# A change to a kernel

A Trainium2 kernel in raw Bass. Each change is traced through the code before it is run; then its result is given, and at the end why.

## The inputs

From the reference program:

~~~python
D_MODEL = 1024
BATCH = 1
SEQ = 256
DEPTH = 1
DA_HEADS = 4
DA_HD = 64
DA_WIDTH = DA_HEADS * 2 * DA_HD
ML_HEADS = 4
ML_HD = 128
ML_WIDTH = ML_HEADS * ML_HD
CONV_W = 4
CHUNK = 64
Q_BLOCK = 128
N_GROUPS = 4
EXPERTS_PER_GROUP = 8
TOP_K = 2
D_EXPERT = 256
EPS = 1e-6
IN_SIZES = (DA_WIDTH, DA_WIDTH, DA_WIDTH,
            2 * ML_WIDTH, ML_WIDTH, ML_WIDTH,
            2 * ML_HEADS,
            D_MODEL, D_MODEL)
N_IN = sum(IN_SIZES)
kernel_name = 'hybrid_diffattn_mlstm_hmoe_adaln'
_drawn_inputs = setup_inputs
def setup_inputs(seed: int = 0) -> dict:
    key = jax.random.key(seed)
    ks = jax.random.split(key, 32)
    L, D, G, E, F = DEPTH, D_MODEL, N_GROUPS, EXPERTS_PER_GROUP, D_EXPERT
    nrm = lambda k, shape, s: jax.random.normal(k, shape, jnp.float32) * s
    f_bias = jnp.broadcast_to(jnp.linspace(3.0, 6.0, ML_HEADS, dtype=jnp.float32), (L, ML_HEADS))
    b_if = jnp.concatenate([nrm(ks[5], (L, ML_HEADS), 0.1),
                            f_bias + nrm(ks[6], (L, ML_HEADS), 0.1)], axis=-1)
    return {
        'x': nrm(ks[0], (BATCH, SEQ, D), 1.0),
        'c': nrm(ks[1], (BATCH, D), 1.0),
        'w_ada': nrm(ks[2], (L, D, 6 * D), 0.5 * D ** -0.5),
        'b_ada': nrm(ks[3], (L, 6 * D), 0.01),
        'norm1': 1.0 + nrm(ks[4], (L, D), 0.02),
        'w_in': nrm(ks[7], (L, D, N_IN), D ** -0.5),
        'b_if': b_if,
        'conv_w': nrm(ks[8], (L, CONV_W, 2 * ML_WIDTH), CONV_W ** -0.5),
        'conv_b': nrm(ks[9], (L, 2 * ML_WIDTH), 0.01),
        'lam_q1': nrm(ks[10], (L, DA_HD), 0.1),
        'lam_k1': nrm(ks[11], (L, DA_HD), 0.1),
        'lam_q2': nrm(ks[12], (L, DA_HD), 0.1),
        'lam_k2': nrm(ks[13], (L, DA_HD), 0.1),
        'diff_norm': 1.0 + nrm(ks[14], (L, 2 * DA_HD), 0.02),
        'mlstm_norm': 1.0 + nrm(ks[15], (L, ML_HD), 0.02),
        'w_br_a': nrm(ks[16], (L, DA_WIDTH, D), DA_WIDTH ** -0.5),
        'w_br_m': nrm(ks[17], (L, ML_WIDTH, D), ML_WIDTH ** -0.5),
        'w_out': nrm(ks[18], (L, D, D), D ** -0.5),
        'norm2': 1.0 + nrm(ks[19], (L, D), 0.02),
        'w_rg': nrm(ks[20], (L, D, G), D ** -0.5),
        'b_rg': nrm(ks[21], (L, G), 0.01),
        'w_re': nrm(ks[22], (L, D, G * E), D ** -0.5),
        'b_re': nrm(ks[23], (L, G * E), 0.01),
        'w_e1': nrm(ks[24], (L, G, E, D, F), D ** -0.5),
        'w_e3': nrm(ks[25], (L, G, E, D, F), D ** -0.5),
        'w_e2': nrm(ks[26], (L, G, E, F, D), F ** -0.5),
        'norm_f': 1.0 + nrm(ks[27], (D,), 0.02),
    }
def setup_inputs(seed=0):
    import zlib
    import numpy as np
    out = dict(_drawn_inputs(seed))
    spreads = {}
    factors = {'b_ada': 4.398,
     'norm1': 6.064,
     'conv_b': 64.0,
     'lam_q1': 8.0,
     'lam_q2': 4.417,
     'diff_norm': 8.0,
     'mlstm_norm': 8.0,
     'norm2': 4.487,
     'b_rg': 8.0,
     'b_re': 8.0,
     'norm_f': 9.676}
    for name, (base, spread) in spreads.items():
        noise = np.random.default_rng([zlib.crc32(name.encode()), seed]).standard_normal(out[name].shape)
        drawn = base * np.exp(spread * noise) if base else spread * noise
        out[name] = __import__('jax').numpy.asarray(drawn.astype(out[name].dtype))
    for name, factor in factors.items():
        out[name] = (out[name] * factor).astype(out[name].dtype)
    return out
~~~

## The kernel

This version passes the check below. Parts that the changes do not touch are left out, as marked.

~~~python
from contextlib import ExitStack
import numpy as np
import concourse.bass as bass
from concourse import mybir
F32 = mybir.dt.float32
F32R = mybir.dt.float32r
I32 = mybir.dt.int32
U32 = mybir.dt.uint32
ALU = mybir.AluOpType
ACT = mybir.ActivationFunctionType
AX = mybir.AxisListType
P = 128
D, T = 1024, 256
KD, TT = D // P, T // P
HEADS, DA_HD = 4, 64
EPS = 1e-6
G, E, F = 4, 8, 256
NE = G * E
QUAD = 4
NQ = NE // QUAD
CAP = P // QUAD
# ... lines 22 to 26 left out
SLOTS = RING + HI + 1
UNIT = 2048
PART = 512
FIRST = 1536
ROWS, NROWS = {}, 0
for _name, _n in (("c", 8), ("norm1", 8), ("norm2", 8), ("b_ada", 48), ("conv_w", 32),
                  ("conv_b", 8), ("diff_norm", 1), ("mlstm_norm", 1)):
    ROWS[_name] = (NROWS, NROWS + _n)
# ... lines 35 to 58 stand in the diff
UP_UNITS = 8
QU = len(QUAD_UNITS)
# ... lines 61 to 63 left out
assert LOOP * QU % YSLOTS == 0 and NQ % LOOP == 0
TURNS = LOOP * QU // YSLOTS
# ... lines 66 to 77 stand in the diff
HT, QKT, GM, MQK, LATE, X_HOME, XN_HOME, ATT, OG = range(SLOTS, SLOTS + 9)
MOD_HOME = (RING - 2, RING - 1, GM, MQK, X_HOME, XN_HOME, ATT, QKT)
def place(n):
    kind, k = UNITS[n]
    if kind == "mod":
# ... lines 83 to 97 stand in the diff
                      ("b_r", (G + NE,)), ("w_r", (KD, G + NE)), ("slot", (TT, QUAD, CAP)), ("iota8", (TT, 8))):
    CONSTS[_name] = (NCONST, _shape)
    NCONST += int(np.prod(_shape))
NFRONT = CONSTS["alibi"][0]
def constants(inputs):
    out = np.zeros((P, NCONST), np.float32)
    def put(name, value):
        c0, shape = CONSTS[name]
        out[:, c0:c0 + int(np.prod(shape))] = np.broadcast_to(value, (P,) + shape).reshape(P, -1)
    i = np.arange(P)
    rows = [np.asarray(inputs[name], np.float32).reshape(-1, P) for name in ROWS]
# ... lines 109 to 115 left out
    w_r = np.concatenate([np.asarray(inputs["w_rg"])[0], np.asarray(inputs["w_re"])[0]], axis=1)
# ... lines 117 to 128 left out
def layouts(inputs):
    def rows(w, c0, n):
        k = w.shape[0] // P
        return w[:, c0:c0 + n].reshape(k, P, n).transpose(1, 0, 2).reshape(P, k * n)
    x, w_ada, w_in = inputs["x"][0], inputs["w_ada"][0], inputs["w_in"][0]
    src = {"in": (w_in, 256), "br_a": (inputs["w_br_a"][0], 512), "br_m": (inputs["w_br_m"][0], 512),
           "out": (inputs["w_out"][0], 256)}
# ... lines 136 to 143 stand in the diff
    out = {name: w.transpose(0, 2, 1, 3).reshape(NE, P, UNIT) for name, w in experts.items()}
    out["xT"] = x.T.reshape(KD, P, T).transpose(1, 0, 2).reshape(P, KD * T)
    out["x"] = x.reshape(TT, P, D).transpose(1, 0, 2).reshape(P, TT * D)
    out["mod"] = w_ada[:, 0:2 * D].T.reshape(2, KD, P, D).transpose(1, 2, 0, 3).reshape(KD, P, UNIT)
# ... lines 148 to 154 stand in the diff
    with ExitStack() as ctx:
        def sb(name, shape, dt=F32):
            return ctx.enter_context(nc.sbuf_tensor(name, [P] + list(shape), dt))
        def sem(name):
            return ctx.enter_context(nc.semaphore(name))
# ... lines 160 to 172 left out
        gm, merged_lo = both("gm", [KD, T])
# ... lines 174 to 177 left out
        o_att = sb("o_att", [4096])
# ... lines 179 to 187 left out
        ga = gm
        gm2 = mqk
        sc = att[:].rearrange("p (h c n) -> p h c n", h=HEADS, c=2)
        rest = raw[:].rearrange("p k n -> p (k n)")
# ... lines 192 to 194 left out
        gt1b = att[:, 0:1024]
        gt2b = att[:, 1024:2048]
        nfb = att[:, 2048:3072]
        yT, yT_hi = qkT, raw_r[:, :, 0:T]
        hT_hi = his_r[:, HI, :].rearrange("p (k n) -> p k n", k=KD)
# ... lines 200 to 206 stand in the diff
        pgate = spare[:, 256:512].rearrange("p (t e n) -> p t e n", t=TT, e=QUAD)
# ... lines 208 to 213 left out
        def K(name):
            c0, shape = CONSTS[name]
# ... lines 216 to 221 left out
        ident, ones, cols, w_r, b_r, lamv = K("ident"), K("ones"), K("cols"), K("w_r"), K("b_r"), K("lam")
# ... lines 223 to 225 left out
        def col(name, i=0, n=1):
            r0 = ROWS[name][0]
            return cols[:, r0 + i:r0 + i + n]
        small_at, small = [0], {}
        def S(name, n=1):
            if name not in small:
                small[name] = (small_at[0], n)
                small_at[0] += n
            a, n = small[name]
            return sm[:, a:a + n]
# ... lines 236 to 248 left out
        cs_b = ctx.enter_context(nc.psum_tensor("cs_b", [P, D], F32))
        bank += [cs_b[:, 0:512], cs_b[:, 512:1024]]
        bank_full = [sem(f"bank_full{i}") for i in range(8)]
        bank_free = [sem(f"bank_free{i}") for i in range(8)]
        def pb(job):
            return bank[BANK[job]]
        def full(job):
            return bank_full[BANK[job]], TURN[job] + 1
        def free(job):
            return bank_free[BANK[job]], TURN[job] + 1
        def filled(ins, job):
            ins.then_inc(bank_full[BANK[job]], 1)
        def release(ins, job):
# ... lines 262 to 269 stand in the diff
        names = ["sq", "std", "xn_r", "cs_r", "cols_r", "mod1", "mod_h", "gates", "gexp", "gln", "grows", "conv_out",
                 "mqk_r", "smax", "pexp", "a_r", "emn", "warg", "wexp", "pv", "h_sq", "var2", "std2", "hn_r", "var3", "std3",
                 "mod2", "wr_r", "merged", "lexp", "lam_e", "x2", "sq2", "var4", "std4", "x2n", "lg_r",
# ... lines 273 to 279 stand in the diff
            return place(n) if n < NPRE else ORDER[(n - NPRE) % XSLOTS]
        def landed_value(n):
            return 16 * sum(slot_of(m) == slot_of(n) for m in range(n + 1))
        def landed_total(i):
            return 16 * sum(slot_of(m) == i for m in range(NPRE + NU))
        def slot(i):
            if i < RING:
                return ring[:, i, :]
            if i < SLOTS:
                return his[:, i - RING, :]
            if i == LATE:
                return late[:, 0:UNIT]
            if i == OG:
                return o_att[:, 0:UNIT]
            if i == ATT:
                return att[:, 0:UNIT]
            return {HT: hT, QKT: qkT, GM: gm, MQK: mqk, X_HOME: x, XN_HOME: xn}[i][:].rearrange("p a n -> p (a n)")
        def unit(n, k):
            return slot(slot_of(n)).rearrange("p (k n) -> p k n", k=k)
        def hi(d):
            return his_r[:, d % HI, :]
        def spent(n):
# ... lines 302 to 307 stand in the diff
        def lows(d):
            return sum(w // PART for w in WIDTH[:d + 1])
        block = ctx.enter_context(nc.Block())
        @block.sync
        def _(sp):
            sp.dma_start(const[:, 0:NFRONT], t["const"][:, 0:NFRONT]).then_inc(const_in, 16)
            for i in range(2):
                sp.dma_start(hT[:, 4 * i:4 * i + 4, :].rearrange("p k n -> p (k n)"), t["xT"][:, 1024 * i:1024 * i + 1024]
                             ).then_inc((xT0_in, xT1_in)[i], 16)
            for n, (kind, k) in enumerate(UNITS):
                i = slot_of(n)
                held = [m for m in range(n) if slot_of(m) == i]
                if held:
                    sp.wait_ge(*spent(held[-1]))
                if kind == "block":
                    sp.dma_start(slot(i)[:, 0:FIRST], t["block"][k]).then_inc(landed[i], 16)
                    continue
                sp.dma_start(slot(i), t["mod"][k] if kind == "mod" else t["rest"][n - NFIRST]).then_inc(landed[i], 16)
                if n == NFIRST + 1:
                    sp.dma_start(const[:, NFRONT:NCONST], t["const"][:, NFRONT:NCONST]).then_inc(const2_in, 16)
                if n == NFIRST + 8:
                    sp.wait_ge(s["mod1"], MOD_HOME.index(X_HOME) + 1)
                    sp.dma_start(x[:].rearrange("p a n -> p (a n)"), t["x"]).then_inc(x_in, 16)
            def load(i, q, u):
# ... lines 332 to 334 left out
                sp.dma_start(slot(i), expert).then_inc(landed[i], 16)
# ... lines 336 to 341 stand in the diff
                    sp.wait_ge(s["x2n"], TT)
                    sp.wait_ge(s["y_set"], 1)
                else:
                    sp.wait_ge(*full(job))
                load(slot_of(NPRE + m), m // QU, m % QU)
            for m in range(XSLOTS, NU):
                sp.wait_ge(used, m - XSLOTS + 1)
                load(slot_of(NPRE + m), m // QU, m % QU)
            sp.wait_ge(s["flag_r"], 1)
            over = sp.value_load(flag[0:1, 0:1], min_val=0, max_val=1)
            with sp.If(over > 0):
                sp.wait_ge(used, NU)
                with sp.Fori(1, PASSES) as p:
                    with sp.Fori(0, NQ // LOOP) as r:
                        for m in range(LOOP * QU):
                            sp.wait_ge(used, (p * (NQ // LOOP) + r) * (LOOP * QU) + (m - YSLOTS + 1))
                            load(ORDER[m % YSLOTS], r * LOOP + m // QU, m % QU)
            for tt in range(TT):
                for c in range(2):
                    sl = slice(512 * c, 512 * c + 512)
# ... lines 362 to 365 left out
        def _(pool):
            pool.wait_ge(*full("ss"))
            pool.memset(vaug[:, :, :, P:P + 1], 1.0).then_inc(s["pads"], 1)
            for d, n in enumerate(DENSE):
                pool.wait_ge(s["w_hi"], d + 1)
                for c in range(0, WIDTH[d], PART):
                    sl = slice(c, c + PART)
# ... lines 373 to 375 left out
        def _(act):
            chain = [0]
            def link(ins):
                chain[0] += 1
                ins.then_inc(act_chain, 1)
                act.wait_ge(act_chain, chain[0])
# ... lines 382 to 419 left out
            def tap(i):
# ... lines 421 to 438 left out
            def values(i):
                act.wait_ge(s["pads"], 1)
                act.wait_ge(*full(f"mv{i}"))
                release(act.activation(vaug[:, :, 2 * i:2 * i + 2, 0:P],
                                       pb(f"mv{i}")[:].rearrange("p (t h n) -> p t h n", t=2, h=2), ACT.Copy), f"mv{i}")
# ... lines 444 to 473 left out
            act.wait_ge(*free("cols"))
            act.activation(S("emn", 8), S("ccol", 16)[:, 8:16], ACT.Exp).then_inc(s["emn"], 1)
            for h in range(HEADS):
                if h % 2:
                    act.wait_ge(*free(f"Mb{h // 2}"))
# ... lines 479 to 487 left out
            for i in range(4):
# ... lines 489 to 496 stand in the diff
                    ins = act.activation(o[:, tt, h * P:(h + 1) * P], pb(f"o{tt}")[:, h * P:(h + 1) * P], ACT.Square,
                                         accum_out=S("ms2", 8)[:, tt * 4 + h:tt * 4 + h + 1])
# ... lines 499 to 501 left out
            for i in range(4):
                act.wait_ge(*full(f"ga{i}"))
# ... lines 504 to 506 left out
            for h in range(HEADS):
                act.wait_ge(*free(f"num{h}"))
# ... lines 509 to 518 left out
            for i in range(2):
                act.wait_ge(*full(f"yaT{i}"))
                for dst in (yT, yT_hi):
                    ins = act.activation(dst[:, 2 * i:2 * i + 2, :], pb(f"yaT{i}")[:].rearrange("p (a n) -> p a n", a=2),
                                         ACT.Identity, scale=S("dgain", 1), bias=0.0)
# ... lines 524 to 530 stand in the diff
                release(act.activation(gm2[:, 2 * i:2 * i + 2, :], pb(f"gm{i}")[:].rearrange("p (a n) -> p a n", a=2),
                                       ACT.Sigmoid), f"gm{i}")
                split(23 + i)
            for i in range(2):
                act.wait_ge(*full(f"ymT{i}"))
# ... lines 536 to 541 left out
            for i in range(4):
                act.wait_ge(s["merged"], i + 1)
                act.activation(merged_hi[:, 2 * i:2 * i + 2, :], ga[:, 2 * i:2 * i + 2, :], ACT.Copy).then_inc(s["m_hi"], 1)
# ... lines 545 to 615 left out
        def _(dve):
            chain = [0]
            def link(ins):
                chain[0] += 1
                ins.then_inc(dve_chain, 1)
                dve.wait_ge(dve_chain, chain[0])
# ... lines 622 to 645 stand in the diff
                dve.wait_ge(landed[slot_of(n)], landed_value(n))
                w = slot(slot_of(n))[:, a * D:(a + 1) * D]
# ... lines 648 to 650 left out
            def modulated_low(k):
                dve.wait_ge(s["h_hi"], k + 1)
                dve.wait_ge(s["h_t"], k + 1)
                dve.tensor_tensor(hT_lo[:, k, :], tbuf[:, k % 2, :], hT_hi[:, k, :].bitcast(F32),
                                  ALU.subtract).then_inc(s["h_lo"], 1)
            def normalize(i):
                two = hT[:, 2 * i:2 * i + 2, :]
                dve.tensor_tensor(two, two, r1b.unsqueeze(1).to_broadcast([P, 2, T]), ALU.mult).then_inc(s["xn_r"], 1)
            dve.wait_ge(const_in, 16)
            dve.tensor_scalar(S("dgain", 1), col("diff_norm"), 1.0 - LAMBDA_INIT, None, ALU.mult)
            dve.scalar_tensor_tensor(out=S("nb", KD), in0=col("b_ada", 8, 8), scalar=1.0, in1=col("norm1", 0, 8),
                                     op0=ALU.add, op1=ALU.mult).then_inc(s["cols_r"], 1)
            dve.wait_ge(s["if_hi"], 1)
            dve.tensor_tensor(w_if_r[:, :, 8:16], K("w_if"), w_if_r[:, :, 0:8].bitcast(F32),
                              ALU.subtract).then_inc(s["if_hi"], 1)
            dve.wait_ge(xT1_in, 16)
            dve.tensor_tensor(squares[:, 6:8, :], hT[:, 6:8, :], hT[:, 6:8, :], ALU.mult).then_inc(s["sq_d"], 1)
            dve.wait_ge(*full("ss"))
# ... lines 669 to 672 left out
            dve.wait_ge(*full("cs0"))
            dve.wait_ge(*full("cs1"))
            modulation(0, 0)
            modulation(0, 1)
            for k in range(KD):
# ... lines 678 to 680 left out
                    modulation(k + 1, 0)
# ... lines 682 to 689 stand in the diff
                dve.wait_ge(*full(f"v{tt}"))
                release(dve.tensor_copy(v[:, tt, :], pb(f"v{tt}")[:]), f"v{tt}")
            dve.wait_ge(const2_in, 16)
# ... lines 693 to 696 left out
            B2, A2 = S("B2", KD), S("A2", KD)
            def gate_inputs():
                dve.wait_ge(*full("ifT"))
                release(dve.tensor_copy(grow[0:4, 0:2, :], pb("ifT")[0:4, :].rearrange("p (a n) -> p a n", a=2)), "ifT")
                dve.wait_ge(*free("ifT"))
# ... lines 702 to 723 left out
            def sums(h):
# ... lines 725 to 752 left out
            sums(0)
            sums(1)
# ... lines 755 to 767 stand in the diff
                job = f"Mb{h // 2}"
                dve.wait_ge(*full(job))
# ... lines 770 to 772 left out
                if h % 2:
                    release(ins, job)
                else:
# ... lines 776 to 786 stand in the diff
            link(dve.reciprocal(S("r2", 8), S("std2", 8)))
            for tt in range(TT):
                release(dve.tensor_tensor(o[:, tt, :].rearrange("p (h n) -> p h n", h=4),
# ... lines 790 to 800 stand in the diff
                dve.wait_ge(*full(job))
                release(dve.scalar_tensor_tensor(out=wts[h], in0=pb(job)[:, 0:384], scalar=P ** -0.5,
                                                 in1=wts[h], op0=ALU.mult, op1=ALU.mult), job)
            def hidden(h):
                job = f"num{h}"
                dve.wait_ge(*full(job))
# ... lines 807 to 813 left out
                for tt in range(TT):
                    ins = dve.scalar_tensor_tensor(out=osig[:, tt, h * P:(h + 1) * P], in0=nd[:, tt, 0:P],
# ... lines 816 to 823 stand in the diff
            decay(2)
            hidden(1)
# ... lines 826 to 833 stand in the diff
                view = osig[:, tt, :].rearrange("p (h n) -> p h n", h=4)
                dve.tensor_tensor(view, view, S("r3", 8)[:, 4 * tt:4 * tt + 4].unsqueeze(2).to_broadcast([P, 4, P]),
                                  ALU.mult).then_inc(s["hn_r"], 1)
            def y_low(name, i):
                dve.wait_ge(*free(f"y{name}T{i}"))
# ... lines 839 to 852 stand in the diff
                dve.tensor_tensor(merged_lo[:, two, :], ga[:, two, :], merged_hi[:, two, :].bitcast(F32),
                                  ALU.subtract).then_inc(s["m_lo"], 1)
            for i in range(4):
                job, view, va = f"brm{i}", gm2[:, 2 * i:2 * i + 2, :], ga[:, 2 * i:2 * i + 2, :]
                dve.wait_ge(*free(f"gm{i}"))
                dve.wait_ge(*full(job))
                release(dve.tensor_tensor(view, pb(job)[:].rearrange("p (a n) -> p a n", a=2), view, ALU.mult), job)
                dve.wait_ge(*free(job))
# ... lines 861 to 864 left out
            def residual(i):
                if i == 0:
                    dve.wait_ge(x_in, 16)
                dve.wait_ge(*full(f"wo{i}"))
# ... lines 869 to 872 left out
                release(dve.tensor_tensor(tv, pb(f"wo{i}")[:].rearrange("p (t n) -> p t n", t=2), g, ALU.mult), f"wo{i}")
# ... lines 874 to 880 stand in the diff
            dve.memset(outs2, 0.0).then_inc(s["o_dve"], 1)
# ... lines 882 to 884 left out
            dve.tensor_scalar(S("var4", TT), S("ms4s", TT), 1.0 / D, EPS, ALU.mult, ALU.add).then_inc(s["var4"], 1)
            dve.wait_ge(s["std4"], 1)
            own(dve.reciprocal(S("r4", TT), S("std4", TT)), "r4", 1)
            lg, g8 = R("lg", TT, 36), R("g8", TT, 8)
            link(dve.memset(g8, -3.0e38))
            dve.wait_ge(*full("lg"))
            release(dve.tensor_tensor(lg, pb("lg")[:, 0:72].rearrange("p (t n) -> p t n", t=2),
                                      S("r4", TT).unsqueeze(2).to_broadcast([P, TT, 36]), ALU.mult), "lg")
            dve.wait_ge(*free("lg"))
# ... lines 894 to 929 left out
            NX = NE + QUAD
            gate, rank = R("gate", TT, NX), R("rank", TT, NX)
            dve.wait_ge(*full("rank"))
            link(dve.scalar_tensor_tensor(out=rank[:, :, 0:NE], in0=pb("rank")[:, 0:2 * NE].rearrange("p (t n) -> p t n", t=2),
                                          scalar=1.0, in1=mask, op0=ALU.add, op1=ALU.mult))
            link(dve.tensor_scalar(rank[:, :, 0:NE], rank[:, :, 0:NE], -1.0, None, ALU.add))
# ... lines 936 to 942 stand in the diff
            link(dve.tensor_scalar(den, R("e2", TT), 1.0, None, ALU.add))
# ... lines 944 to 964 left out
                dve.tensor_tensor(pone[:], K("slot"), rank[:, :, at].unsqueeze(3).to_broadcast([P, TT, QUAD, CAP]),
                                  ALU.is_equal).then_inc(s["moe_chain"], 1)
# ... lines 967 to 969 left out
            def quad(q, it, b):
# ... lines 971 to 981 left out
                for c in range(2):
                    sl = slice(512 * c, 512 * c + 512)
# ... lines 984 to 1001 left out
            dve.wait_ge(nf_in, 16)
            for tt in range(TT):
# ... lines 1004 to 1007 left out
                dve.scalar_tensor_tensor(out=v5, in0=S("ms5", 4)[:, 2 * tt + 1:2 * tt + 2], scalar=1.0 / D, in1=m5,
                                         op0=ALU.mult, op1=ALU.add).then_inc(s["var5"], 1)
                dve.wait_ge(s["std5"], tt + 1)
                link(dve.reciprocal(r5, S("std5", TT)[:, tt:tt + 1]))
                for c in range(2):
                    sl = slice(512 * c, 512 * c + 512)
                    dve.scalar_tensor_tensor(out=x[:, tt, sl], in0=y_banks[2 * tt + c][:], scalar=r5, in1=nfb[:, sl],
# ... lines 1015 to 1061 stand in the diff
            def product(out, a, b, nk):
# ... lines 1063 to 1117 left out
            for k in range(KD):
# ... lines 1119 to 1123 left out
                pe.wait_ge(s["h_lo"], k + 1)
                first_pass(k, w_hi, hT_lo[:, k, :], False, False)
                pe.wait_ge(s["w_lo"], lows(k))
# ... lines 1127 to 1133 stand in the diff
                pe.matmul(ps[0:16, 0:T], w_if_r[:, k, :], hT_hi[:, k, :], start=(k == 0), stop=False, skip_group_check=True)
            for k in range(KD):
# ... lines 1136 to 1145 left out
            for h in range(HEADS):
                proj_T(f"ml{h}", hsrc, next_dense(8))
                if h == 0:
                    for i in range(4):
                        pe.wait_ge(*free(f"qk{i}"))
                scores(h)
            ps = take("ifT")
            pe.wait_ge(*free("if"))
            for g in range(2):
                ins = pe.matmul(ps[0:4, g * T:(g + 1) * T], K("stack")[0:16, 4 * g:4 * g + 4], grow[0:16, 2, :],
                                start=True, stop=True)
# ... lines 1157 to 1165 stand in the diff
                for j in range(3):
# ... lines 1167 to 1172 left out
            pe.wait_ge(const2_in, 16)
# ... lines 1174 to 1178 left out
            for i in range(2):
                ps = take(f"Mb{i}")
                for j in range(2):
# ... lines 1182 to 1188 stand in the diff
            def times_v(h):
                pe.wait_ge(*free(f"aT{h}"))
# ... lines 1191 to 1205 left out
            transpose_a(2)
            transpose_a(3)
# ... lines 1208 to 1215 stand in the diff
            for k in range(KD):
# ... lines 1217 to 1224 left out
            def numerator(h):
                ps = take(f"num{h}")
                pe.wait_ge(*free(f"ms{h}"))
                pe.wait_ge(*free("mv0"))
                pe.wait_ge(*free("mv1"))
                n = P + 1
                pe.matmul(ps[:, 0:n], wts[h][:, 0:P], vaug[:, 0, h, :], start=True, stop=True)
# ... lines 1232 to 1239 stand in the diff
            numerator(0)
# ... lines 1241 to 1246 left out
            for i in range(2):
                ps = take(f"yaT{i}")
                pe.wait_ge(*free("o0"))
                pe.wait_ge(*free("o1"))
# ... lines 1251 to 1266 left out
            for name, y0 in (("a", 0), ("m", 4)):
# ... lines 1268 to 1270 left out
                for u in range(2):
# ... lines 1272 to 1278 stand in the diff
                proj(f"wo{i}", merged_src, next_dense(8))
# ... lines 1280 to 1290 left out
            turn_x(0)
# ... lines 1292 to 1298 stand in the diff
                    for tt in range(TT):
# ... lines 1300 to 1302 left out
            for i in range(3):
                pe.wait_ge(*free(f"x2T{i}"))
                logits((2 * i, 2 * i + 1))
            turn_x(3)
            pe.wait_ge(*free("x2T3"))
            filled(logits((6, 7)), "lg")
            for job in ("x2T1", "wo3", "x2T2", "x2T3"):
                pe.wait_ge(*free(job))
            for tt in range(TT):
                for c in range(2):
# ... lines 1313 to 1320 stand in the diff
            tri = K("tri")
# ... lines 1322 to 1359 left out
            def up(w, r, j, b):
                half = slice(0, F) if w == "w1" else slice(F, 2 * F)
# ... lines 1362 to 1368 left out
            def down(r, j):
                wt = [arrived("w2", e, r, j) for e in range(QUAD)]
                for c in range(2):
                    for f in range(2):
                        for e in range(QUAD):
                            ins = pe.matmul(out_banks[c][e * CAP:(e + 1) * CAP, :], hidT[:, f, e * CAP:(e + 1) * CAP],
                                            wt[e][:, f, 512 * c:512 * c + 512], start=(f == 0), stop=(f == 1),
                                            tile_position=(0, e * CAP))
# ... lines 1377 to 1430 left out
~~~

## The check

Each version is built for the chip and then run in the instruction-level simulator with its race detector on. The run must end, and the outputs must be finite and agree with the reference within bounds. A version can fail by a data race, a semaphore race, a deadlock, NaN or inf, wrong values, a read of memory that it has not written, or a refusal by the build. The simulator fills memory that was never written with NaN and refuses most reads of bytes that still belong to an earlier tile.

## Change 1, to the kernel above

~~~diff
--- before.py
+++ after.py
@@ -35,24 +35,27 @@
     NROWS += _n
 C_Q, C_K, C_V, C_MQK, C_MV, C_MO, C_IF, C_GA, C_GM = 0, 512, 1024, 1536, 2560, 3072, 3584, 3592, 4616
 def unit_list():
-    def ada(i):
-        return [("ada", (i, k)) for k in range(0, KD, 2)]
+    def ada(*parts):
+        return [("ada", part) for part in parts]
     def w_in(c0, n):
         return [("in", c0 + 256 * i) for i in range(n)]
     units = [u for k in range(KD) for u in (("mod", k), ("block", k))]
-    units += w_in(C_MQK, 4) + w_in(C_MV, 2) + ada(3) + w_in(C_MO, 1) + ada(4) + w_in(C_MO + 256, 1)
-    units += w_in(C_GA, 1) + ada(2) + w_in(C_GA + 256, 3) + w_in(C_GM, 4)
-    units += [("br_a", 0), ("br_a", 512), ("br_m", 0), ("br_m", 512)] + ada(5)
+    units += w_in(C_MQK, 4) + w_in(C_MV, 2) + ada((3, 0)) + w_in(C_MO, 1) + ada((3, 1), (3, 2)) + w_in(C_MO + 256, 1)
+    units += ada((3, 3)) + w_in(C_GA, 1) + ada((4, 0), (4, 1)) + w_in(C_GA + 256, 1) + ada((4, 2), (4, 3))
+    for i, c0 in enumerate((C_GA + 512, C_GA + 768, C_GM, C_GM + 256, C_GM + 512, C_GM + 768)):
+        units += w_in(c0, 1) + ada((2, i) if i < 4 else (5, i - 4))
+    units += [("br_a", 0)] + ada((5, 2)) + [("br_a", 512)] + ada((5, 3)) + [("br_m", 0), ("br_m", 512)]
     units += [("out", 256 * i) for i in range(4)]
     return units
 def unit_jobs():
-    jobs = [name for k in range(KD) for name in (f"mod{k}", f"k{k}")]
-    jobs += ["ml0", "ml1", "ml2", "ml3", "mv0", "mv1"] + ["ada3"] * 4 + ["mo0"] + ["ada4"] * 4 + ["mo1", "ga0"] + ["ada2"] * 4
-    jobs += [f"ga{i}" for i in range(1, 4)] + [f"gm{i}" for i in range(4)]
-    return jobs + ["bra1", "bra3", "brm1", "brm3"] + ["ada5"] * 4 + [f"wo{i}" for i in range(4)]
+    jobs = [f"ml{i}" for i in range(4)] + ["mv0", "mv1", "mo0", "mo1"] + [f"ga{i}" for i in range(4)]
+    jobs += [f"gm{i}" for i in range(4)] + ["bra1", "bra3", "brm1", "brm3"] + [f"wo{i}" for i in range(4)]
+    jobs = iter(jobs)
+    return [None if kind in ("mod", "block", "ada") else next(jobs) for kind, _ in UNITS]
 UNITS = unit_list()
 NPRE = len(UNITS)
 NFIRST = 2 * KD
+ADA = [n for n, (kind, _) in enumerate(UNITS) if kind == "ada"]
 DENSE = [n for n, (kind, _) in enumerate(UNITS) if kind not in ("ada", "mod")]
 WIDTH = [FIRST if UNITS[n][0] == "block" else UNIT for n in DENSE]
 QUAD_UNITS = [(w, e) for w in ("w1", "w3", "w2") for e in range(QUAD)]
@@ -66,12 +69,13 @@
 NU = NQ * QU
 QUAD_POS = {u: i for i, u in enumerate(QUAD_UNITS)}
 FIRST_JOBS = ([("ss", 0), ("cs0", 6), ("cs1", 7)] + [(f"qk{i}", i) for i in range(4)] + [("v0", 4), ("v1", 5)])
-JOBS = (["if", "ml0", "s0", "s1", "ml1", "s2", "s3", "ml2", "s4", "s5", "ml3", "s6", "s7", "ifT", "mv0", "mv1", "ada3", "mo0",
-         "adaT3", "aT0", "aT1", "cols", "Mb0", "Mb1", "ada4", "mo1", "o0", "o1", "aT2", "aT3", "ga0", "adaT4", "ada2", "ga1",
-         "rb", "gt1b0", "gt1b1", "ms0", "ms1", "ga2", "num0", "ms2", "num1", "ms3", "ga3", "num2", "num3"]
+JOBS = (["if", "ml0", "s0", "s1", "ml1", "s2", "s3", "ml2", "s4", "s5", "ml3", "s6", "s7", "ifT", "mv0", "mv1", "mo0",
+         "aT0", "aT1", "cols", "Mb0", "Mb1", "mo1", "o0", "o1", "aT2", "aT3", "ga0", "ga1",
+         "rb", "ms0", "ms1", "ga2", "num0", "ms2", "num1", "ms3", "ga3", "num2", "num3"]
         + ["yaT0", "yaT1"] + [f"gm{i}" for i in range(4)] + ["ymT0", "ymT1"]
-        + [f"bra{i}" for i in range(4)] + [f"brm{i}" for i in range(4)]
-        + ["ada5", "wo0", "wo1", "wo2", "x2T0", "x2T1", "wo3", "x2T2", "lg", "x2T3", "gt2b0", "gt2b1", "rank"])
+        + [f"bra{i}" for i in range(4)] + [f"brm{i}" for i in range(4)] + ["gt1b0", "gt1b1"])
+TAIL = (("wo0", None), ("wo1", None), ("wo2", 6), ("x2T0", 7), ("x2T1", None), ("wo3", None), ("x2T2", None), ("lg", None),
+        ("x2T3", None), ("gt2b0", None), ("gt2b1", 6), ("rank", 7))
 UNIT_JOB = unit_jobs()
 def hi_slot(job):
     return RING + [UNIT_JOB[n] for n in DENSE].index(job) % HI
@@ -83,15 +87,19 @@
         return MOD_HOME[k]
     return k if kind == "block" else (RING - 2 + n - NFIRST) % RING
 LAST = [place(n) for n in range(NPRE - RING, NPRE)]
-RELEASES = [(LATE, "ymT1"), (LAST[0], "brm1"), (QKT, "brm3"), (LAST[1], "brm3")] + [(i, "ada5") for i in LAST[2:6]]
+RELEASES = [(LATE, "ymT1"), (LAST[0], "bra1"), (LAST[1], "sum15"), (LAST[2], "bra3"), (LAST[3], "sum16"), (LAST[4], "brm1"),
+            (QKT, "brm3"), (LAST[5], "brm3")]
 RELEASES += [(MQK, "merged"), (LAST[6], "wo0"), (LAST[7], "wo1"), (hi_slot("wo1"), "wo1"), (LAST[8], "wo2"),
              (hi_slot("wo2"), "wo2"), (LAST[9], "wo3"), (hi_slot("wo3"), "wo3"), (SLOTS - 1, "wo3"), (GM, "wo3"),
              (HT, "lg"), (OG, "sq2"), (X_HOME, "x2n")]
 ORDER = [i for i, _ in RELEASES]
 assert len(set(ORDER)) == XSLOTS
-BANK, TURN = {}, {}
-for _name, _bank in FIRST_JOBS + [(n, (6 + i) % 8) for i, n in enumerate(JOBS)]:
-    BANK[_name], TURN[_name] = _bank, sum(b == _bank for b in BANK.values())
+BANK, TURN, HELD = {}, {}, [0] * 8
+for _name, _bank in FIRST_JOBS + [(n, None) for n in JOBS] + list(TAIL):
+    if _bank is None:
+        _bank = sum(_n in JOBS or (_n, None) in TAIL for _n in BANK) % 6
+    BANK[_name], TURN[_name] = _bank, HELD[_bank]
+    HELD[_bank] += 1
 CONSTS, NCONST = {}, 0
 for _name, _shape in (("cols", (NROWS,)), ("ident", (P,)), ("ones", (P,)), ("w_if", (KD, 8)), ("b_if", (1,)),
                       ("stack", (8,)), ("alibi", (HEADS, 384)), ("mask", (384,)), ("lam", (4, DA_HD)), ("tri", (P,)),
@@ -136,8 +144,8 @@
     rest = []
     for kind, at in UNITS[NFIRST:]:
         if kind == "ada":
-            i, k0 = at
-            rest.append(rows(w_ada[k0 * P:(k0 + 2) * P], i * D, D))
+            c0 = at[0] * D + at[1] * 256
+            rest.append(w_ada[:, c0:c0 + 256].T.reshape(2, P, D).transpose(1, 0, 2).reshape(P, UNIT))
         else:
             rest.append(rows(src[kind][0], at, src[kind][1]))
     experts = {name: inputs[f"w_{name}"][0].reshape(NE, k, P, n) for name, k, n in (("e1", 8, F), ("e3", 8, F), ("e2", 2, D))}
@@ -148,7 +156,6 @@
     out["block"] = w_in[:, 0:FIRST].reshape(KD, P, FIRST)
     out["rest"] = np.stack(rest)
     out["const"] = constants(inputs)
-    out["gt1"], out["gt2"] = (inputs["b_ada"][0][i * D:(i + 1) * D] for i in (2, 5))
     out["norm_f"] = inputs["norm_f"]
     return {name: np.ascontiguousarray(w, dtype=np.float32) for name, w in out.items()}
 def build(nc, t, out):
@@ -200,7 +207,6 @@
         merged_hi = hT_hi
         sig, act_a, hid = tmp[:, 0, 0:F], tmp[:, 0, F:2 * F], tmp[:, 1, 0:F]
         hidT = WT[:].rearrange("p b n -> p (b n)")[:, 0:2 * P].rearrange("p (f n) -> p f n", f=2)
-        arow = sb("arow", [2, 256])
         rbias = sb("rbias", [G + NE])
         spare = const[:, CONSTS["alibi"][0]:CONSTS["alibi"][0] + 1024]
         pone = spare[:, 0:256].rearrange("p (t e n) -> p t e n", t=TT, e=QUAD)
@@ -262,8 +268,8 @@
             ins.then_inc(bank_free[BANK[job]], 1)
         y_banks = [pb(job) for job in ("x2T1", "wo3", "x2T2", "x2T3")]
         token_bank, up_bank, out_banks = pb("lg"), pb("gt2b0"), (pb("gt2b1"), pb("rank"))
-        x_in, xT0_in, xT1_in, const_in, const2_in, nf_in, gt1_in, gt2_in, out_done = (
-            sem(n) for n in ("x_in", "xT0_in", "xT1_in", "const_in", "const2_in", "nf_in", "gt1_in", "gt2_in", "out_done"))
+        x_in, xT0_in, xT1_in, const_in, const2_in, nf_in, out_done = (
+            sem(n) for n in ("x_in", "xT0_in", "xT1_in", "const_in", "const2_in", "nf_in", "out_done"))
         landed = [sem(f"landed{i}") for i in range(SLOTS + 9)]
         used = sem("used")
         dve_chain, act_chain = sem("dve_chain"), sem("act_chain")
@@ -273,7 +279,7 @@
                  "rexp", "mask_r", "flag_r", "pads", "sq5", "var5", "std5", "y_out",
                  "g_full", "g_evac", "pg_ready", "pt_full", "pt_evac", "sig_r", "hid_done", "hT_evac",
                  "o_dve", "scat", "act_end", "dve_end", "moe_chain", "y_full", "r_chain", "w_hi", "w_lo", "h_hi",
-                 "h_t", "y_set", "sq_d", "tap", "rz", "sc1", "k_done", "h_lo", "if_hi", "y_lo", "m_hi", "m_lo", "r4"]
+                 "h_t", "y_set", "sums", "gate_c", "sq_d", "tap", "rz", "sc1", "k_done", "h_lo", "if_hi", "y_lo", "m_hi", "m_lo", "r4"]
         s = {n: sem(n) for n in names}
         w_e = {"w1": t["e1"], "w3": t["e3"], "w2": t["e2"]}
         def slot_of(n):
@@ -302,6 +308,8 @@
             kind, k = UNITS[n]
             if kind == "mod":
                 return s["mod1"], k + 1
+            if kind == "ada":
+                return s["sums"], ADA.index(n) + 1
             if kind == "block":
                 return (s["k_done"], k + 1) if k < KD - 1 else full("v1")
             return full(UNIT_JOB[n])
@@ -336,6 +344,8 @@
             for m, (_, job) in enumerate(RELEASES):
                 if job == "merged":
                     sp.wait_ge(s["merged"], 4)
+                elif job[:3] == "sum":
+                    sp.wait_ge(s["sums"], int(job[3:]))
                 elif job == "sq2":
                     sp.wait_ge(s["sq2"], 1)
                 elif job == "x2n":
@@ -489,8 +499,6 @@
                 act.wait_ge(*free(f"ml{i}"))
                 pair = mqk[:, 2 * i:2 * i + 2, :].rearrange("p a n -> p (a n)")
                 act.activation(pair, pair, ACT.Silu).then_inc(s["mqk_r"], 1)
-            act.wait_ge(s["a_r"], 8)
-            act.dma_start(gt1b, t["gt1"].partition_broadcast(P)).then_inc(gt1_in, 16)
             for tt in range(TT):
                 act.wait_ge(*full(f"o{tt}"))
                 for h in range(HEADS):
@@ -524,7 +532,6 @@
                 release(ins, f"yaT{i}")
             act.wait_ge(*full("num2"))
             act.wait_ge(*full("num3"))
-            act.dma_start(gt2b, t["gt2"].partition_broadcast(P)).then_inc(gt2_in, 16)
             act.dma_start(nfb, t["norm_f"].partition_broadcast(P)).then_inc(nf_in, 16)
             for i in range(4):
                 act.wait_ge(*full(f"gm{i}"))
@@ -622,24 +629,11 @@
             def own(ins, name, n):
                 ins.then_inc(s[name], 1)
                 dve.wait_ge(s[name], n)
-            def rows(i):
-                dve.wait_ge(*full(f"ada{i}"))
-                if i in (2, 5):
-                    last = {2: "adaT4", 5: "adaT3"}[i]
-                    dve.wait_ge(*full(last))
-                release(dve.tensor_copy(arow[:, i % 2, :], pb(f"ada{i}")[:, 0:256]), f"ada{i}")
-            def columns(dst, i):
-                dve.wait_ge(*full(f"adaT{i}"))
-                turned = pb(f"adaT{i}")[:, 0:256].rearrange("p (j u r) -> p u j r", j=2, u=4)[:, :, :, 0]
-                release(dve.tensor_tensor(dst.rearrange("p (u j) -> p u j", u=4), turned,
-                                          col("b_ada", 8 * i, 8).rearrange("p (u j) -> p u j", u=4), ALU.add),
-                        f"adaT{i}")
-                dve.wait_ge(*free(f"adaT{i}"))
             def spread(dst, g):
                 for i in range(2):
                     job, sl = f"gt{g}b{i}", slice(512 * i, 512 * i + 512)
                     dve.wait_ge(*full(job))
-                    release(dve.tensor_tensor(dst[:, sl], pb(job)[:], dst[:, sl], ALU.add), job)
+                    release(dve.tensor_copy(dst[:, sl], pb(job)[:]), job)
             m1 = S("m1", 16)
             def modulation(k, a):
                 n = 2 * k
@@ -682,8 +676,17 @@
                 modulated_low(k)
                 if k < KD - 1:
                     modulation(k + 1, 1)
-            for i in range(2):
-                release(dve.memset(S("fence", 2)[:, i:i + 1], 0.0), f"cs{i}")
+            m2 = S("m2", 32)
+            def sums_of(i, u):
+                n = UNITS.index(("ada", (i, u)))
+                dve.wait_ge(landed[slot_of(n)], landed_value(n))
+                for a in range(2):
+                    w, at = slot(slot_of(n))[:, a * D:(a + 1) * D], 8 * (i - 2) + 2 * u + a
+                    ins = dve.tensor_tensor_reduce(w, w, cs_b[:], 1.0, 0.0, ALU.mult, ALU.add, m2[:, at:at + 1])
+                ins.then_inc(s["sums"], 1)
+                dve.wait_ge(s["sums"], ADA.index(n) + 1)
+            def columns(dst, i):
+                return dve.tensor_tensor(dst, m2[:, 8 * (i - 2):8 * (i - 1)], col("b_ada", 8 * i, 8), ALU.add)
             dve.wait_ge(*full("if"))
             release(dve.tensor_scalar(grow[0:16, 2, :], pb("if")[0:16, 0:T], K("b_if")[0:16, :], None, ALU.add), "if")
             for tt in range(TT):
@@ -755,13 +758,12 @@
             mix(0)
             sums(2)
             mix(1)
-            rows(3)
             gate_sums()
             sums(3)
             mix(2)
             mix(3)
-            columns(B2, 3)
-            dve.tensor_copy(S("B2_r", KD), B2).then_inc(s["mod2"], 1)
+            sums_of(3, 0)
+            sums_of(3, 1)
             dve.wait_ge(*full("cols"))
             release(dve.tensor_copy(S("ccol", 16), pb("cols")[:, 0:16]), "cols")
             def decay_arg(h):
@@ -776,11 +778,9 @@
                     ins.then_inc(s["warg"], 1)
             for h in range(HEADS):
                 decay_arg(h)
-            rows(4)
-            columns(A2, 4)
-            own(dve.scalar_tensor_tensor(out=A2, in0=A2, scalar=1.0, in1=col("norm2", 0, 8),
-                                         op0=ALU.add, op1=ALU.mult), "mod2", 2)
-            rows(2)
+            sums_of(3, 2)
+            sums_of(3, 3)
+            columns(B2, 3).then_inc(s["mod2"], 1)
             dve.wait_ge(s["h_sq"], 1)
             dve.tensor_scalar(S("var2", 8), S("ms2", 8), 1.0 / P, EPS, ALU.mult, ALU.add).then_inc(s["var2"], 1)
             dve.wait_ge(s["std2"], 1)
@@ -790,11 +790,15 @@
                                           pb(f"o{tt}")[:].rearrange("p (h n) -> p h n", h=4),
                                           S("r2", 8)[:, 4 * tt:4 * tt + 4].unsqueeze(2).to_broadcast([P, 4, P]),
                                           ALU.mult), f"o{tt}")
+            for u in range(4):
+                sums_of(4, u)
+            link(columns(A2, 4))
+            own(dve.scalar_tensor_tensor(out=A2, in0=A2, scalar=1.0, in1=col("norm2", 0, 8),
+                                         op0=ALU.add, op1=ALU.mult), "mod2", 2)
             dve.wait_ge(*full("rb"))
             release(dve.tensor_tensor(rbias[:], pb("rb")[:, 0:G + NE], b_r[:], ALU.add), "rb")
             dve.wait_ge(*free("rb"))
-            for k in range(KD):
-                dve.tensor_scalar(w_r[:, k, :], w_r[:, k, :], A2[:, k:k + 1], None, ALU.mult).then_inc(s["wr_r"], 1)
+            dve.tensor_tensor(w_r[:], w_r[:], A2.unsqueeze(2).to_broadcast([P, KD, G + NE]), ALU.mult).then_inc(s["wr_r"], 1)
             def decay(h):
                 dve.wait_ge(s["wexp"], h + 1)
                 job = f"ms{h}"
@@ -816,8 +820,6 @@
                                                    scalar=S("rd", 2)[:, tt:tt + 1], in1=osig[:, tt, h * P:(h + 1) * P],
                                                    op0=ALU.mult, op1=ALU.mult)
                 release(ins, job)
-            dve.wait_ge(gt1_in, 16)
-            spread(gt1b, 1)
             decay(0)
             decay(1)
             hidden(0)
@@ -826,8 +828,10 @@
             decay(3)
             hidden(2)
             hidden(3)
+            sums_of(2, 0)
             dve.wait_ge(s["h_sq"], 2)
             dve.tensor_scalar(S("var3", 8), S("ms3", 8), 1.0 / P, EPS, ALU.mult, ALU.add).then_inc(s["var3"], 1)
+            sums_of(2, 1)
             dve.wait_ge(s["std3"], 1)
             link(dve.reciprocal(S("r3", 8), S("std3", 8)))
             for tt in range(TT):
@@ -839,14 +843,22 @@
                 a = 2 * i + (4 if name == "m" else 0)
                 dve.tensor_tensor(yT_lo[:, a:a + 2, :], yT[:, a:a + 2, :], yT_hi[:, a:a + 2, :].bitcast(F32),
                                   ALU.subtract).then_inc(s["y_lo"], 1)
-            for name in ("a", "m"):
-                for i in range(2):
-                    y_low(name, i)
+            y_low("a", 0)
+            y_low("a", 1)
+            sums_of(2, 2)
+            sums_of(2, 3)
+            columns(S("G1", KD), 2).then_inc(s["gate_c"], 1)
+            y_low("m", 0)
+            y_low("m", 1)
             for i in range(4):
+                sums_of(5, i)
                 job, view = f"bra{i}", ga[:, 2 * i:2 * i + 2, :]
                 dve.wait_ge(*free(f"ga{i}"))
                 dve.wait_ge(*full(job))
                 release(dve.tensor_tensor(view, pb(job)[:].rearrange("p (a n) -> p a n", a=2), view, ALU.mult), job)
+            columns(S("G2", KD), 5).then_inc(s["gate_c"], 1)
+            for i in range(2):
+                release(dve.memset(S("fence", 2)[:, i:i + 1], 0.0), f"cs{i}")
             def merged_low(i):
                 two = slice(2 * i, 2 * i + 2)
                 dve.wait_ge(s["m_hi"], i + 1)
@@ -874,7 +886,7 @@
                 dve.wait_ge(*free(f"wo{i}"))
                 xv = x[:, :, 256 * i:256 * i + 256]
                 own(dve.tensor_tensor(xv, xv, tv, ALU.add), "x2", i + 1)
-            rows(5)
+            spread(gt1b, 1)
             for i in range(4):
                 residual(i)
             dve.memset(ptg[:, 1], 0.0).then_inc(s["pt_evac"], 1)
@@ -936,7 +948,6 @@
             dve.tensor_tensor(pone[:], K("slot"), rank[:, :, 0:QUAD].unsqueeze(3).to_broadcast([P, TT, QUAD, CAP]),
                               ALU.is_equal).then_inc(s["moe_chain"], 1)
             link(dve.tensor_scalar(rank[:, :, NE:NX], rank[:, :, 0:QUAD], -float(CAP), None, ALU.add))
-            dve.wait_ge(gt2_in, 16)
             spread(gt2b, 2)
             dve.wait_ge(s["rexp"], 3)
             den = R("den", TT)
@@ -1015,47 +1026,23 @@
                                              op0=ALU.mult, op1=ALU.mult).then_inc(s["y_out"], 1)
         @block.tensor
         def _(pe):
-            at = [0]
             def take(job):
                 if TURN[job]:
                     pe.wait_ge(bank_free[BANK[job]], TURN[job])
                 return bank[BANK[job]]
-            def next_unit(k):
-                n = at[0]
-                at[0] += 1
-                pe.wait_ge(landed[slot_of(n)], landed_value(n))
-                return unit(n, k)
-            def ada(i):
-                ps = take(f"ada{i}")
-                for k0 in range(0, KD, 2):
-                    w = next_unit(2)
-                    for k in range(k0, k0 + 2):
-                        for u in range(4):
-                            ins = pe.matmul(ps[32 * u:32 * u + 32, 0:256], S("cs", 8)[:, k:k + 1].to_broadcast([P, 32]),
-                                            w[:, k - k0, 256 * u:256 * u + 256], start=(k == 0), stop=(k == KD - 1),
-                                            tile_position=(0, 32 * u))
-                filled(ins, f"ada{i}")
-            def ada_turn(i):
-                ps = take(f"adaT{i}")
-                pe.wait_ge(*free(f"ada{i}"))
-                for j in range(2):
-                    ins = pe.transpose(ps[:, j * P:(j + 1) * P], arow[:, i % 2, j * P:(j + 1) * P], ident)
-                filled(ins, f"adaT{i}")
-            def ada_spread(i, g, half):
+            def gate_rows(g, half):
                 ps = take(f"gt{g}b{half}")
-                pe.wait_ge(*free(f"ada{i}"))
-                for j in range(2):
-                    u = 2 * half + j
-                    ins = pe.matmul(ps[:, j * 256:(j + 1) * 256], ident[:, 32 * u:32 * u + 1].to_broadcast([P, P]),
-                                    arow[:, i % 2, :], start=True, stop=True)
+                pe.wait_ge(s["gate_c"], g)
+                for j in range(4):
+                    k = 4 * half + j
+                    ins = pe.matmul(ps[:, j * P:(j + 1) * P], S(f"G{g}", KD)[:, k:k + 1].to_broadcast([P, P]), ident,
+                                    start=True, stop=True)
                 filled(ins, f"gt{g}b{half}")
             dense = [0]
             def next_dense(k):
                 d = dense[0]
                 dense[0] += 1
                 n = DENSE[d]
-                assert n == at[0]
-                at[0] += 1
                 pe.wait_ge(s["w_hi"], d + 1)
                 return hi(d).rearrange("p (k n) -> p k n", k=k), \
                     ring_r[:, slot_of(n), :].rearrange("p (k n) -> p k n", k=k), ((s["w_lo"], lows(d)),)
@@ -1127,7 +1114,7 @@
                 ins = first_pass(k, w_lo, hT_hi[:, k, :], False, k == KD - 1)
                 if k < 7:
                     ins.then_inc(s["k_done"], 1)
-            at[0], dense[0] = DENSE[KD - 1] + 1, KD
+            dense[0] = KD
             ps = take("if")
             pe.wait_ge(s["if_hi"], 2)
             for k in range(KD):
@@ -1157,9 +1144,7 @@
             filled(ins, "ifT")
             proj("mv0", hsrc, next_dense(8))
             proj("mv1", hsrc, next_dense(8))
-            ada(3)
             proj("mo0", hsrc, next_dense(8))
-            ada_turn(3)
             def transpose_a(h):
                 ps = take(f"aT{h}")
                 pe.wait_ge(s["a_r"], 2 * h + 2)
@@ -1182,7 +1167,6 @@
                     pick = ident[0:4, 2 * i + j:2 * i + j + 1].to_broadcast([4, P])
                     ins = pe.matmul(ps[:, j * T:(j + 1) * T], pick, grow[0:4, 3, :], start=True, stop=True)
                 filled(ins, f"Mb{i}")
-            ada(4)
             proj("mo1", hsrc, next_dense(8))
             pe.wait_ge(*free("v0"))
             pe.wait_ge(*free("v1"))
@@ -1208,8 +1192,6 @@
             gate_a(0)
             times_v(2)
             times_v(3)
-            ada_turn(4)
-            ada(2)
             gate_a(1)
             ps = take("rb")
             pe.wait_ge(s["mod2"], 1)
@@ -1232,8 +1214,6 @@
                 pe.matmul(ps[:, n:2 * n], wts[h][:, P:T], vaug[:, 0, h, :], start=True, stop=False)
                 filled(pe.matmul(ps[:, n:2 * n], wts[h][:, T:384], vaug[:, 1, h, :], start=False, stop=True),
                        f"num{h}")
-            ada_spread(2, 1, 0)
-            ada_spread(2, 1, 1)
             mscores(0)
             mscores(1)
             gate_a(2)
@@ -1272,7 +1252,8 @@
                     w = next_dense(4)
                     for i in range(2):
                         proj_T(f"br{name}{2 * u + i}", src, w, 2 * i, 4)
-            ada(5)
+            gate_rows(1, 0)
+            gate_rows(1, 1)
             pe.wait_ge(s["m_hi"], 4)
             merged_src = (lambda k: merged_hi[:, k, :], lambda k: merged_lo[:, k, :], ((s["m_lo"], 4),))
             def out_proj(i):
@@ -1292,7 +1273,7 @@
             turn_x(1)
             out_proj(3)
             turn_x(2)
-            pe.wait_ge(s["wr_r"], KD)
+            pe.wait_ge(s["wr_r"], 1)
             pl = take("lg")
             def logits(ks):
                 for k in ks:
@@ -1313,8 +1294,8 @@
                     ins = pe.matmul(y_banks[2 * tt + c][:], ident, x[:, tt, 512 * c:512 * c + 512], start=True, stop=False,
                                     skip_group_check=True)
             ins.then_inc(s["y_set"], 1)
-            ada_spread(5, 2, 0)
-            ada_spread(5, 2, 1)
+            gate_rows(2, 0)
+            gate_rows(2, 1)
             ps = take("rank")
             pe.wait_ge(s["mask_r"], 1)
             m = R("mask", TT, NE)
~~~

### Trace

1. The hunks in order.
- Unit list: 16 `ada` units become 256-column pieces interleaved with dense units; `unit_jobs` gives None for mod, block and ada.
- Banks: JOBS rotate over banks 0-5, and TAIL pins wo2, x2T0, gt2b1 and rank to 6 and 7.
- RELEASES: `sum15` and `sum16` are added.
- Layout: `ada` is stored transposed; `gt1`, `gt2` and `arow` go.
- Semaphores: `sums` and `gate_c` are added; `gt1_in` and `gt2_in` go.
- SP: `spent` and the release loop learn `sums`.
- ACT: the two gate DMAs and the `a_r` wait go.
- DVE: `rows` goes, `sums_of` and `columns` use `m2`, the fence moves late, `wr_r` becomes one increment, and `spread` becomes a copy placed just before `residual`.
- PE: `ada`, `ada_turn` and `ada_spread` go, and `gate_rows` comes in.

2. Ring slots. After NFIRST there are 4+2+1+1+2+1+1+1+2+1+2 = 18 units, then 12, then 6, then 4: 40, as before. LAST is indexed 0 to 9. Its last ten are br_a 0, ada(5,2), br_a 512, ada(5,3), br_m 0, br_m 512 and four out. ADA order is 3,4,2,5, so (5,2) is sum 15 and (5,3) is sum 16. RELEASES names bra1, sum15, bra3, sum16, brm1 and brm3 in that order. The first part is still 8 entries, so the total stays 21.

3. Banks. JOBS indices: if 0→b0, ml0→b1, mo0 16→b4, cols 19→b1, Mb0→b2, o0 23→b5, rb 29→b5, gm0 42→b0, bra0 48→b0, brm3 55→b1, gt1b0 56→b2, gt1b1 57→b3. TAIL: wo0 b4, wo1 b5, wo2 b6, x2T0 b7, x2T1 b0, wo3 b1, x2T2 b2, lg b3, x2T3 b4, gt2b0 b5, gt2b1 b6, rank b7. The y banks are 0,1,2,4; token 3, up 5, out 6 and 7: eight distinct banks. `cs_b` owns 6 and 7 until the fence, which follows all sixteen sums; wo2 waits for one release. No live bank is shared.

4. Could the tighter rotation hang? s7 (b0) now needs s3 released. The score handling lines are left out, so that pair cannot be settled. Later: aT2 needs cols, released after (3,0) and (3,1), whose units 6 and 8 replace early block slots. rb needs o0, released before the four ada-4 sums. num3 needs num0, released by `hidden(0)`. gm0 needs ms3, bra0 needs gm0, and gt1b0 needs bra2. The printed lines contain no cycle.

5. Could the ring hang through `sums`? Unit 19, ada(2,0), replaces unit 9, ada(3,2): sums 3. Unit 23 replaces unit 13: sums 5. Unit 30, br_a, needs ga3, and before it unit 29 needs sums 9. DVE does (2,0) before any `yaT` wait. ACT `split(26)` needs unit 34, behind unit 33, which needs sums 11. DVE reaches that after `y_low("a",1)`, whose ACT release precedes the gm loop. Unit 39 needs sums 14, done before merged is complete. This closes.

6. Values. `w_ada[:, c0:c0+256].T.reshape(2, P, D)` puts column c0+128a+p on partition p, and `at = 8*(i-2)+2*u+a` runs 0..31 in a width of 32. `columns` takes 8(i-2) to 8(i-1) and adds bias group i. `gate_rows` multiplies a broadcast column by `ident`, so output (m,n) is G[n]. Right. The DVE instruction has one PSUM input and one SBUF input, which is legal.

7. B2. The old code wrote `S("B2_r", KD)` and signalled mod2; the new code writes only B2. The rb matmul lines are left out, so whether they read B2 or B2_r is not visible. The risk stays open. The size of `sm` is also unseen.

8. `wr_r`. One instruction follows `full("rb")`, and A2 is fenced by `own(..., "mod2", 2)`. PE waits for 1. Closed.

9. The removed ACT waits. The nfb DMA into att still follows `full("num2")`, hence PE is past the aT transposes, which waited for `a_r`. Closed.

10. gt1b, now produced late. The writer in `spread` is `release(dve.tensor_copy(dst[:, sl], pb(job)[:]), job)`, which increments bank_free[2] and bank_free[3], with no DVE wait on either release. Next comes `residual(0)`: `wait_ge(x_in, 16)`, `wait_ge(*full("wo0"))`, four lines left out, then a `tensor_tensor` on `pb("wo0")` and `g`, the gate slice of gt1b for columns 0:256.

11. Does one of those waits imply that the copy has completed? x_in comes from SP after mod1. wo0 sits in b4 and takes brm0's release; PE also waits for `m_hi` and `m_lo`, which precede the copy. PE takes gt1b1 in b3, needing bra3, not the copy of gt1b0. The first PE waiter on a gt1b release is x2T2 in b2, much later. So nothing printed ties the copy's completion to the read.

12. Does queue order suffice? The Trainium skill's VectorE page says the DRAIN does not make a same-engine read-after-write safe. It adds that a semaphore or one intervening DVE op removes the stale read. Here the gt1b1 copy intervenes, so the chip would probably read fresh bytes, but no semaphore orders the pair. The kernel itself fences such pairs: `link`, `own`, `dve.wait_ge(*free(f"wo{i}"))`. Before the change, gt1b was followed by decay, hidden and many own waits. gt2b still has `link(... den ...)` before its use. For residual(1) on, `own(... "x2", 1)` covers the copy. Only the first trip is bare.

13. Weighing. Slots, turns, layout and sums hold on the printed lines. The faults left are the unfenced gt1b copy read by `residual(0)`, present on every schedule, and the possible unwritten B2_r, which rests on an unseen line. The forecast is a reported data race on gt1b, with moderate confidence because four lines inside `residual` are left out.

Verdict before the run: it fails with a data race (chance of passing: 36 in 100).

### Result

The version failed with a data race.

~~~text
RaceCondition: Single-core race (core 0)
READ(o_att) without proper synchronization with prior op WRITE(o_att) which is DVE instruction #267, but this READ is only synchronized with DVE instructions through #266.
Prior Instruction I-1828 : DVE TensorCopy wait:S[bank_full2]>=11 out=[dt.float32@o_att_set+1024:[[4096, 128], [1, 512]]] in=[dt.float32@bank2_set:[[512, 128], [1, 512]]]  update:S[bank_free2]++1
Current Instruction I-1833 : DVE TensorTensor wait:S[bank_full4]>=11 out=[dt.float32@tmp_set:[[1024, 128], [1, 512]]] in=[dt.float32@bank4_set:[[512, 128], [1, 512]], dt.float32@o_att_set+1024:[[4096, 128], [0, 2], [1, 256]]] op=AluOpType.mult  update:S[bank_free4]++1
~~~

## Trying a fix

Steps 10 to 12 found this: #267 (I-1828) is `spread`'s copy of gt1b0 from bank2; I-1833 is `residual(0)`'s multiply, synchronized only through #266. The intervening copy is no fence. A wait on each release in `spread` supplies one and covers gt2b too.

~~~diff
--- before.py
+++ after.py
@@ -635,4 +635,5 @@
                     dve.wait_ge(*full(job))
                     release(dve.tensor_copy(dst[:, sl], pb(job)[:]), job)
+                    dve.wait_ge(*free(job))
             m1 = S("m1", 16)
             def modulation(k, a):
~~~

Each wait counts the increment carried by the copy just before it, so it cannot deadlock. The next users of banks 2 and 3, x2T2 and lg, are filled only after that release, so their later increments are ordered behind it. Both halves of gt1b and gt2b are then complete before any read. What remains is a fault this one hid: an unseen reader of `B2_r`, or something in the expert phase. Chance of passing: 77 in 100.

The patched version passed the check.

The pass confirms that waits on the copies' releases end the race, and it shows no second fault; the patched version was not run on a chip. The patch cures the fault with more order than needed: it adds four waits, where one after the second gt1b copy would do. The reads of gt2b were already covered by the later `link`. No run tested the gt2b waits alone.

## Why change 1 failed

The rule that decides the case, used by the code's own `link` and `own`, is that a DVE read of a DVE result needs a wait on a semaphore that covers the writer, or an explicit drain. Before the change, `link(dve.reciprocal(S("r3", 8), S("std3", 8)))` and `dve.wait_ge(*free(job))` in the loop over the `brm` jobs stood between `spread` and `residual`. Both wait on the increment of a DVE instruction later than the copies, and so gave that cover.

On a chip, the VectorE page says one intervening DVE op removes the measured stale read. The gt1b1 copy intervenes, so this pair is likely harmless there (not run).

The trace in hindsight. The forecast was right, and by the real cause. Steps 10 to 12 decided it. The recounted banks (gt1b0 b2, wo0 b4), the 21 releases and the sums thresholds 3, 5, 9, 11 and 14 agree with the code. The pass of the patched version settles, for the simulator, step 7's B2_r and `sm` size and step 4's s7 pair; all three rested on left-out lines, and the patched version keeps those lines. Step 11 relied on four unseen lines of `residual`; the message confirms that they held no covering wait.

To carry over. When a DVE producer is moved next to its DVE consumer, look for an explicit drain, or for a wait on the producer's own increment or on that of a later DVE compute instruction; a wait on another engine's job counts only if that job waited for the producer or for a later DVE compute instruction.
